# A change to a kernel

A Trainium2 kernel in raw Bass for eight cores. Each change is traced through the code before it is run; then its result is given, and at the end why.

## The reference

~~~python
import jax, jax.numpy as jnp
from jax import lax
import numpy as np
D_MODEL = 2048
BATCH = 8
SEQ = 2048
DEPTH = 1
HEAD_DIM = 128
N_HEADS_SB = 8
N_HEADS_FOX = 8
D_SB = N_HEADS_SB * HEAD_DIM
D_FOX = N_HEADS_FOX * HEAD_DIM
D_FF = -(-8 * D_MODEL // (3 * 256)) * 256
Q_BLOCK = 128
RMS_EPS = 1e-6
SPLIT_SIZES = (D_SB, D_SB, D_SB, D_FOX, D_FOX, D_FOX, N_HEADS_FOX, D_MODEL, D_MODEL)
SPLIT_POINTS = (D_SB, 2 * D_SB, 3 * D_SB,
                3 * D_SB + D_FOX, 3 * D_SB + 2 * D_FOX, 3 * D_SB + 3 * D_FOX,
                3 * D_SB + 3 * D_FOX + N_HEADS_FOX,
                3 * D_SB + 3 * D_FOX + N_HEADS_FOX + D_MODEL)
D_IN = 3 * D_SB + 3 * D_FOX + N_HEADS_FOX + 2 * D_MODEL
kernel_name = "hybrid_stickbreak_forgetting_gated_block"
def rms_norm(x, g):
    xf = x.astype(jnp.float32)
    y = xf * lax.rsqrt(jnp.mean(xf * xf, axis=-1, keepdims=True) + RMS_EPS)
    return (y * g.astype(jnp.float32)).astype(x.dtype)
def split_heads(t, n_heads):
    b, s, _ = t.shape
    return t.reshape(b, s, n_heads, HEAD_DIM).transpose(0, 2, 1, 3)
def merge_heads(t):
    b, h, s, d = t.shape
    return t.transpose(0, 2, 1, 3).reshape(b, s, h * d)
def stick_breaking_block(q_blk, k, v, q_start):
    tq, tk = q_blk.shape[2], k.shape[2]
    z = jnp.einsum("bhqd,bhkd->bhqk", q_blk, k).astype(jnp.float32) * (HEAD_DIM ** -0.5)
    t_idx = q_start + jnp.arange(tq)[:, None]
    s_idx = jnp.arange(tk)[None, :]
    mask = s_idx < t_idx
    log_keep = jnp.where(mask, jax.nn.log_sigmoid(-z), 0.0)
    between = lax.cumsum(log_keep, axis=3, reverse=True) - log_keep
    w = jnp.where(mask, jnp.exp(jax.nn.log_sigmoid(z) + between), 0.0)
    return jnp.einsum("bhqk,bhkd->bhqd", w.astype(v.dtype), v)
def forgetting_block(q_blk, k, v, cum_q, cum_k, q_start):
    tq, tk = q_blk.shape[2], k.shape[2]
    logits = jnp.einsum("bhqd,bhkd->bhqk", q_blk, k).astype(jnp.float32) * (HEAD_DIM ** -0.5)
    logits = logits + cum_q[..., :, None] - cum_k[..., None, :]
    t_idx = q_start + jnp.arange(tq)[:, None]
    s_idx = jnp.arange(tk)[None, :]
    logits = jnp.where(s_idx <= t_idx, logits, -jnp.inf)
    p = jax.nn.softmax(logits, axis=-1)
    return jnp.einsum("bhqk,bhkd->bhqd", p.astype(v.dtype), v)
def token_mixer(u, w_in, b_forget, w_branch_sb, w_branch_fox, w_out):
    s = u.shape[1]
    proj = u @ w_in
    q_sb, k_sb, v_sb, q_fx, k_fx, v_fx, f_logit, g_sb, g_fx = jnp.split(proj, SPLIT_POINTS, axis=-1)
    q_sb, k_sb, v_sb = (split_heads(t, N_HEADS_SB) for t in (q_sb, k_sb, v_sb))
    q_fx, k_fx, v_fx = (split_heads(t, N_HEADS_FOX) for t in (q_fx, k_fx, v_fx))
    log_f = jax.nn.log_sigmoid((f_logit + b_forget).astype(jnp.float32))
    cum = lax.cumsum(log_f.transpose(0, 2, 1), axis=2)
    outs_sb, outs_fx = [], []
    for i in range(s // Q_BLOCK):
        q0, q1 = i * Q_BLOCK, (i + 1) * Q_BLOCK
        outs_sb.append(stick_breaking_block(q_sb[:, :, q0:q1], k_sb[:, :, :q1], v_sb[:, :, :q1], q0))
        outs_fx.append(forgetting_block(q_fx[:, :, q0:q1], k_fx[:, :, :q1], v_fx[:, :, :q1],
                                        cum[:, :, q0:q1], cum[:, :, :q1], q0))
    o_sb = merge_heads(jnp.concatenate(outs_sb, axis=2))
    o_fx = merge_heads(jnp.concatenate(outs_fx, axis=2))
    merged = jax.nn.sigmoid(g_sb) * (o_sb @ w_branch_sb) + jax.nn.sigmoid(g_fx) * (o_fx @ w_branch_fox)
    return merged @ w_out
def swiglu(u, w_gate, w_up, w_down):
    return (jax.nn.silu(u @ w_gate) * (u @ w_up)) @ w_down
def setup_inputs(seed: int = 0) -> dict:
    key = jax.random.key(seed)
    ks = jax.random.split(key, 14)
    f32 = jnp.float32
    def dense(k, fan_in, fan_out):
        return jax.random.normal(k, (DEPTH, fan_in, fan_out), f32) * (fan_in ** -0.5)
    def gain(k):
        return 1.0 + 0.02 * jax.random.normal(k, (DEPTH, D_MODEL), f32)
    return {
        "x": jax.random.normal(ks[0], (BATCH, SEQ, D_MODEL), f32),
        "norm_mix_pre": gain(ks[1]),
        "norm_mix_post": gain(ks[2]),
        "w_in": dense(ks[3], D_MODEL, D_IN),
        "b_forget": 3.0 + 0.1 * jax.random.normal(ks[4], (DEPTH, N_HEADS_FOX), f32),
        "w_branch_sb": dense(ks[5], D_SB, D_MODEL),
        "w_branch_fox": dense(ks[6], D_FOX, D_MODEL),
        "w_out": dense(ks[7], D_MODEL, D_MODEL),
        "norm_ffn_pre": gain(ks[8]),
        "norm_ffn_post": gain(ks[9]),
        "w_ffn_gate": dense(ks[10], D_MODEL, D_FF),
        "w_ffn_up": dense(ks[11], D_MODEL, D_FF),
        "w_ffn_down": dense(ks[12], D_FF, D_MODEL),
    }
def reference(x, norm_mix_pre, norm_mix_post, w_in, b_forget, w_branch_sb, w_branch_fox, w_out,
              norm_ffn_pre, norm_ffn_post, w_ffn_gate, w_ffn_up, w_ffn_down):
    h = x
    for l in range(DEPTH):
        mix = token_mixer(rms_norm(h, norm_mix_pre[l]), w_in[l], b_forget[l],
                          w_branch_sb[l], w_branch_fox[l], w_out[l])
        h = h + rms_norm(mix, norm_mix_post[l])
        ff = swiglu(rms_norm(h, norm_ffn_pre[l]), w_ffn_gate[l], w_ffn_up[l], w_ffn_down[l])
        h = h + rms_norm(ff, norm_ffn_post[l])
    return h
~~~

## The kernel

This version passes the check below. Parts that the changes do not touch are left out, as marked.

~~~python
import numpy as np
import ml_dtypes
from contextlib import ExitStack
import concourse.bass as bass
import concourse.mybir as mybir
from concourse.bass_utils import run_bass_kernel_spmd
F32 = mybir.dt.float32
BF16 = mybir.dt.bfloat16
AF = mybir.ActivationFunctionType
ALU = mybir.AluOpType
D = 2048
S = 2048
# ... lines 13 to 16 left out
KC = D // 128
FC = DFF // 128
NB = S // 128
# ... lines 20 to 26 left out
class Res:
    __slots__ = ("name", "w", "rs")
    def __init__(self, name):
        self.name = name
        self.w = None
        self.rs = {}
# ... lines 33 to 37 left out
class Eng:
    def __init__(self, kb, name):
        self.kb = kb
# ... lines 41 to 46 left out
    def wait(self, ev):
# ... lines 48 to 50 left out
        self.prog.append(("w", sem, val))
        self.waited[sem] = val
    def tick(self):
        if self.count >= EPOCH:
            self.sem = self.kb.new_sem("e_" + self.name)
            self.own_sems.add(self.sem)
# ... lines 57 to 59 left out
    def replay(self, eng):
        for it in self.prog:
            if it[0] == "w":
                eng.wait_ge(it[1], it[2])
            else:
                _, calls, sem, inc = it
# ... lines 66 to 72 left out
class KB:
# ... lines 74 to 82 left out
    def new_sem(self, name):
        self.nsem += 1
        return self.stack.enter_context(self.nc.semaphore(f"{name}_{self.nsem}"))
    def dsem(self, name):
        return DSem(self.new_sem("d_" + name))
# ... lines 88 to 108 left out
    def op(self, E, meth, kw, reads=(), writes=()):
        return self.group(E, [(meth, kw)], reads, writes)
    def group(self, E, calls, reads=(), writes=()):
# ... lines 112 to 119 left out
    def dma(self, Q, ds, out, in_, reads=(), writes=()):
        return self.dma_multi(Q, ds, [(out, in_)], reads, writes)
    def dma_multi(self, Q, ds, pairs, reads=(), writes=()):
        for ev in self._deps(reads, writes):
            Q.wait(ev)
        Q.prog.append(("o", [("dma_start", dict(out=o, in_=i)) for o, i in pairs], ds.sem, 16))
        ds.count += 16 * len(pairs)
        ev = (ds.sem, ds.count)
        self._commit(ev, reads, writes)
        return ev
class Alloc:
    BASE = 16512
    LIMIT = 16512 + 212736
    def __init__(self, nc):
        self.nc = nc
        self.top = self.BASE
# ... lines 136 to 138 left out
    def mark(self):
        return self.top
    def release(self, m):
        keep = []
        for it in self.live:
            (self.dead if it[0] >= m else keep).append(it)
        self.live = keep
        self.top = m
# ... lines 147 to 151 left out
    def register(self, off, end, res):
        for (o, e, r) in self.dead:
            if o < end and off < e:
                evs = list(r.rs.items())
                if r.w is not None:
                    evs.append(r.w)
                for s_, v in evs:
                    if res.rs.get(s_, 0) < v:
                        res.rs[s_] = v
        self.live.append((off, end, res))
    def alloc(self, name, shape, dtype):
        nbytes = int(np.prod(shape[1:])) * (2 if dtype == BF16 else 4)
        off = (self.top + 63) // 64 * 64
        assert off + nbytes <= self.LIMIT, f"SBUF overflow allocating {name}: {off + nbytes - self.LIMIT} over"
        self.top = off + nbytes
# ... lines 167 to 170 left out
class Filler:
    def __init__(self, items, nticks):
        self.items = list(items)
# ... lines 174 to 182 left out
    def burst(self, k):
        for _ in range(k):
            if self.items:
                self.items.pop(0)()
    def flush(self):
        while self.items:
            self.items.pop(0)()
class Slot:
    def __init__(self, kb, name, shape, dtype, dma=False):
        self.t = kb.al.alloc(name, shape, dtype)
        self.r = Res(name)
        kb.al.register(kb.al.last_off, kb.al.last_end, self.r)
        self.ds = kb.dsem(name) if dma else None
        self.kb = kb
        self.name = name
        self.off = kb.al.last_off
    def view(self, shape, dtype):
        kb = self.kb
        kb.al.n += 1
        return kb.nc.alloc_sbuf_tensor_at(f"{self.name}_v{kb.al.n}", shape, dtype, offset=self.off)
class WStream:
    def __init__(self, kb, stage, q):
        self.kb = kb
        self.stage = list(stage)
# ... lines 207 to 212 stand in the diff
        self.nc = 0
        self.nu = 0
    def add(self, src, dst, own=False):
        self.items.append((src, dst, own))
    def queue(self, q):
        self.q = q
        for sl in self.stage:
            sl.ds = self.kb.dsem(sl.name)
    def load(self):
        sl = self.stage[self.turn % len(self.stage)]
        self.turn += 1
        src = self.items[len(self.at)][0]
        self.kb.dma(self.q, sl.ds, sl.t[:, :, :].rearrange("p a b -> p (a b)"),
                    src.rearrange("p a b -> p (a b)"), writes=[sl.r])
        self.at.append(sl)
    def pump(self):
        kb = self.kb
        while self.nc < len(self.items):
            src, dst, own = self.items[self.nc]
            if self.nc >= self.nu + (self.far if own else self.ahead):
                break
# ... lines 234 to 244 stand in the diff
        self.nu += 1
        self.pump()
        return dst
def build_nc(debug=None, upto=99):
    nc = bass.Bass("TRN2", target_bir_lowering=False)
    G = {}
    G["wqkv_t"] = nc.dram_tensor("wqkv_t", [48, 128, KC, 128], F32, kind="ExternalInput").ap()
    G["wf_t"] = nc.dram_tensor("wf_t", [128, KC, 8], F32, kind="ExternalInput").ap()
    G["wg_t"] = nc.dram_tensor("wg_t", [32, 128, KC, 128], F32, kind="ExternalInput").ap()
    G["wb_t"] = nc.dram_tensor("wb_t", [KC, 128, 2 * NH, 128], F32, kind="ExternalInput").ap()
    G["wo_t"] = nc.dram_tensor("wo_t", [16, 128, 4, 512], F32, kind="ExternalInput").ap()
    G["wfg_t"] = nc.dram_tensor("wfg_t", [FC, 128, KC, 128], F32, kind="ExternalInput").ap()
    G["wfu_t"] = nc.dram_tensor("wfu_t", [FC, 128, KC, 128], F32, kind="ExternalInput").ap()
    G["wfd_t"] = nc.dram_tensor("wfd_t", [44, 128, 4, 512], F32, kind="ExternalInput").ap()
    G["bf_d"] = nc.dram_tensor("bfg", [128, 128], F32, kind="ExternalInput").ap()
    G["cbf_d"] = nc.dram_tensor("cbf", [128, 3 * 128], BF16, kind="ExternalInput").ap()
    G["cf_d"] = nc.dram_tensor("cf32", [128, 4 * 128 + 1], F32, kind="ExternalInput").ap()
    G["x"] = nc.dram_tensor("x", [S, D], F32, kind="ExternalInput").ap()
    G["grow"] = nc.dram_tensor("grow", [4, 128, D], F32, kind="ExternalInput").ap()
    G["out"] = nc.dram_tensor("out", [S, D], F32, kind="ExternalOutput").ap()
    G["OTs"] = nc.dram_tensor("OTs", [2 * NH, DH, S], BF16).ap()
    G["Ls"] = nc.dram_tensor("Ls", [NH, NB, 128], F32).ap()
    G["mixs"] = nc.dram_tensor("mixs", [S, D], F32).ap()
    G["hs"] = nc.dram_tensor("hs", [S, D], F32).ap()
    G["u2s"] = nc.dram_tensor("u2s", [S, D], BF16).ap()
    G["ffs"] = nc.dram_tensor("ffs", [S, D], F32).ap()
    G["dbg"] = None
    if debug is not None:
        G["dbg"] = {k: nc.dram_tensor("dbg_" + k, shp, dt, kind="ExternalOutput").ap()
                    for k, (shp, dt) in debug.items()}
    with ExitStack() as top:
        arena = top.enter_context(nc.sbuf_tensor("arena", [128, 212736], mybir.dt.uint8))
        kb = KB(nc, top)
        kb.al = Alloc(nc)
# ... lines 279 to 286 left out
        with nc.Block() as block:
            @block.sync
            def _(e):
                kb.sp.replay(e)
            @block.tensor
            def _(e):
                kb.pe.replay(e)
            @block.scalar
            def _(e):
                kb.act.replay(e)
            @block.vector
            def _(e):
                kb.dve.replay(e)
            @block.gpsimd
            def _(e):
                kb.pool.replay(e)
    return nc
def _emit(nc, kb, banks, pairs, G, upto):
    PE, ACT, DVE, POOL, SP = kb.pe, kb.act, kb.dve, kb.pool, kb.sp
    al = kb.al
# ... lines 307 to 309 left out
    OTs, mixs, hs, ffs, u2s, dbg = G["OTs"], G["mixs"], G["hs"], G["ffs"], G["u2s"], G["dbg"]
    xn, grow, Ls = G["x"], G["grow"], G["Ls"]
    final_events = []
# ... lines 313 to 328 left out
    rst = Slot(kb, "rst", [128, 64], F32)
    wf32 = Slot(kb, "wf32", [128, KC, 8], F32, dma=True)
    wfb = Slot(kb, "wfb", [128, KC, 8], BF16)
    zf = Slot(kb, "zf", [128, 128], F32)
# ... lines 333 to 335 left out
    wst = [Slot(kb, f"wst{i}", [128, KC, 128], F32, dma=True) for i in range(2)]
# ... lines 337 to 354 left out
    def dump(name, src_ap, src_res, dst_ap=None):
        if dbg is None or name not in dbg:
            return
        ds = kb.dsem("dbg" + name)
        ev = kb.dma(SP, ds, dbg[name] if dst_ap is None else dst_ap, src_ap, reads=[src_res])
        final_events.append(ev)
    def finish():
        for ev in final_events:
            SP.wait(ev)
    def mk_qkv(par):
        q_ = Slot(kb, f"qT{par}", [128, S], BF16)
        k_ = Slot(kb, f"kT{par}", [128, S], BF16)
        v_ = Slot(kb, f"V{par}", [128, NB, 128], BF16)
        return (q_, k_, v_)
    m_q = al.mark()
    al.top = al.LIMIT - 6 * S
    qkv = [mk_qkv(0)]
    al.top = m_q
    al.LIMIT -= 6 * S
    NXS = 5
    xs = [Slot(kb, f"xs{i}", [128, D], F32, dma=True) for i in range(NXS)]
# ... lines 376 to 381 stand in the diff
    pb = [banks[0], banks[1]]
    rs1r = [Res(f"rs1_{i}") for i in range(NB)]
    def xload(i):
        kb.dma(SP, xs[i % NXS].ds, xs[i % NXS].t[:, :], xn[i * 128:(i + 1) * 128, :], writes=[xs[i % NXS].r])
    def front_block(i):
        x, u = xs[i % NXS], ut[i % 2]
        kb.op(ACT, "activation", dict(out=sqj.t[:, :], in_=x.t[:, :], func=AF.Square, accum_out=rs1.t[:, i:i + 1]),
              reads=[x.r], writes=[sqj.r, rs1r[i]])
        kb.op(ACT, "activation", dict(out=rs1.t[:, 16 + i:17 + i], in_=rs1.t[:, i:i + 1], func=AF.Ln, scale=1.0 / D,
                                      bias=eps_f), reads=[cf.r], writes=[rs1r[i]])
        kb.op(ACT, "activation", dict(out=rs1.t[:, 32 + i:33 + i], in_=rs1.t[:, 16 + i:17 + i], func=AF.Exp, scale=-0.5),
              writes=[rs1r[i]])
        kb.op(DVE, "scalar_tensor_tensor", dict(out=u.t[:, :], in0=x.t[:, :], scalar=rs1.t[:, 32 + i:33 + i],
                                                in1=g1.t[:, :], op0=ALU.mult, op1=ALU.mult),
# ... lines 396 to 398 left out
    def front_turn(i):
        u = ut[i % 2]
        hf, c0 = i // 8, (i % 8) * 128
        for g in range(2):
            bt, br_ = banks[(2, 3, 6, 7)[2 * (i % 2) + g]]
# ... lines 404 to 408 left out
            src = btb[:, 0:1024].rearrange("p (a b) -> p a b", b=128)
            dst = uTh[hf].t[:, 8 * g:8 * g + 8, c0:c0 + 128]
            if g == 0:
                kb.op(ACT, "activation", dict(out=dst, in_=src, func=AF.Copy), writes=[br_, uTr[i]])
            else:
                kb.op(DVE, "tensor_copy", dict(out=dst, in_=src), writes=[br_, uTg[i]])
    bF, rF = banks[4]
    def f_block(blk):
        calls = [("matmul", dict(out=bF[:, blk:128:NB], lhsT=uTs(k, blk * 128, (blk + 1) * 128),
                                 rhs=wfb.t[:, k, :], start=(k == 0), stop=(k == KC - 1))) for k in range(KC)]
        kb.group(PE, calls, reads=[uTr[blk], uTg[blk], wfb.r], writes=[rF])
    evq = []
    clock = {"t": 0, "row": 0, "step": 0, "defer": False}
    def run_evq(bank=None, before=1 << 30):
        for it in list(evq):
            if it[2] < before and (bank is None or it[0] == bank):
                evq.remove(it)
                it[1]()
    def take_bank(i):
        run_evq(bank=i)
        return banks[i]
    def defer(bank, fn):
        if clock["defer"]:
# ... lines 432 to 437 stand in the diff
                  reads=[bfg.r], writes=[rF, zf.r])
            kb.op(DVE, "tensor_scalar", dict(out=za.t[:, :], in0=zf.t[:, :], scalar1=-1.0, scalar2=None, op0=ALU.mult),
                  reads=[zf.r], writes=[za.r])
            kb.op(DVE, "tensor_tensor", dict(out=zf.t[:, :], in0=zf.t[:, :], in1=za.t[:, :], op=ALU.max),
                  reads=[za.r], writes=[zf.r])
            kb.op(ACT, "activation", dict(out=zf.t[:, :], in_=zf.t[:, :], func=AF.Exp, scale=-1.0), writes=[zf.r])
            kb.op(ACT, "activation", dict(out=zf.t[:, :], in_=zf.t[:, :], func=AF.Ln, bias=ones_f[:, 0:1]),
                  reads=[cf.r], writes=[zf.r])
            kb.op(DVE, "tensor_scalar", dict(out=za.t[:, :], in0=za.t[:, :], scalar1=0.0, scalar2=None, op0=ALU.max),
                  writes=[za.r])
            kb.op(DVE, "tensor_tensor", dict(out=zf.t[:, :], in0=zf.t[:, :], in1=za.t[:, :], op=ALU.add),
                  reads=[za.r], writes=[zf.r])
        def g1_():
            bt, br_ = take_bank(cnt["p"] % 2)
            cnt["p"] += 1
            kb.op(PE, "matmul", dict(out=bt[:, 0:128], lhsT=zf.t[:, :], rhs=tri_f, start=True, stop=True),
                  reads=[zf.r, cf.r], writes=[br_])
            kb.op(DVE, "tensor_copy", dict(out=za.t[:, :], in_=bt[:, 0:128]), writes=[br_, za.r])
            kb.op(PE, "matmul", dict(out=bt[:, 128:256], lhsT=pre_f, rhs=za.t[:, :], start=True, stop=True),
                  reads=[za.r, cf.r], writes=[br_])
            kb.op(DVE, "tensor_copy", dict(out=mx.t[:, 0:1], in_=bt[:, 255:256]), writes=[br_, mx.r])
# ... lines 459 to 463 left out
    def proj_items(par, w3=None):
        qT, kT, V = qkv[par]
        got = {}
        def wsl(j):
            if w3 is not None:
                return w3[j]
            if j not in got:
                got[j] = ws.use()
            return got[j]
        def qk_item(j, dst, tc, sc):
            st_ = {}
            def half(a):
                def f():
                    w = wsl(j)
                    if a == 0:
                        st_["i"] = cnt["p"] % 2
                        st_["b"] = take_bank(st_["i"])
                        cnt["p"] += 1
                    bt, br_ = st_["b"]
                    kb.group(PE, [("matmul", dict(out=bt[:, :], lhsT=w.t[:, k, :],
                                                  rhs=uTs(k, tc * 512, (tc + 1) * 512),
# ... lines 485 to 493 stand in the diff
            st_ = {}
            def half(a):
                def f():
                    w = wsl(2)
                    if a == 0:
                        st_["i"] = cnt["p"] % 2
                        st_["b"] = take_bank(st_["i"])
                        cnt["p"] += 1
                    bt, br_ = st_["b"]
                    calls = []
                    for j in (2 * a, 2 * a + 1):
                        blk = 4 * g + j
                        calls += [("matmul", dict(out=bt[:, j * 128:(j + 1) * 128], lhsT=uTs(k, blk * 128, (blk + 1) * 128),
# ... lines 507 to 523 stand in the diff
            ws.add(wqkv_t[br_ * 24 + j * 8 + h_], wbf[len(ws.items) % 4])
    xload(0)
    kb.dma(SP, g1.ds, g1.t[:, :], grow[0], writes=[g1.r])
# ... lines 527 to 534 stand in the diff
    front_block(0)
    for i in range(NB):
        if i + 1 < NB:
            front_block(i + 1)
# ... lines 539 to 547 stand in the diff
        if i % 4 == 3:
            tc = i // 4
            todo += [lambda b_=b_: f_block(b_) for b_ in range(4 * tc, 4 * tc + 4)]
            todo += kits[2 * tc:2 * tc + 2] + vits[2 * tc:2 * tc + 2] + qits[2 * tc:2 * tc + 2]
# ... lines 552 to 557 stand in the diff
    WTr = [[WT[e].r] + [Res(f"WT{e}_{r}") for r in range(1, 4)] for e in range(2)]
    for e in range(2):
        for r_ in WTr[e][1:]:
            kb.al.register(WT[e].off, WT[e].off + (12 + 4 * e) * 1024, r_)
    Wr = [Slot(kb, f"W{i}", [128, S], BF16, dma=True) for i in range(4)]
# ... lines 563 to 569 stand in the diff
    g0_, gits = gate_items()
    g0_()
    ws.queue(POOL)
    ws.ahead = 2
    kb.op(DVE, "memset", dict(ap=Pr.t[:, :], constant=1.0), writes=[Pr.r])
    kp = [Slot(kb, f"kp{i}", [128, S], F32) for i in range(2)]
    def fox_setup():
        al.release(m_row)
        fx["lg"] = [Slot(kb, f"lg{i}", [128, S], F32) for i in range(2)]
    def loadL(h, part):
        if h >= NH:
            return
        sl = fx["Lhi"] if part else fx["Llo"][h % 2]
        src = Ls[h:h + 1, 8 * part:8 * part + 8, :].rearrange("h b t -> h (b t)").broadcast_to([128, 1024])
        kb.dma(POOL, sl.ds, sl.t[:, :], src, reads=[L_res], writes=[sl.r])
    pieces = []
    for hx in range(2 * NH):
        for i in range(NB - 1, -1, -1):
            n = 128 * (i + 1)
            if n > 1024:
                pieces.append((hx, i, 1024, n, False))
                pieces.append((hx, i, 0, 1024, True))
            else:
                pieces.append((hx, i, 0, n, True))
    G_ = len(pieces)
# ... lines 595 to 601 stand in the diff
        t, rs = zp[g % 2]
        calls = []
        for cc in range(a, b, 512):
            e = min(cc + 512, b)
            dg = e == 128 * (i + 1)
            calls.append(("matmul", dict(out=t[:, cc - a:e - a], lhsT=qT.t[:, i * 128:(i + 1) * 128], rhs=kT.t[:, cc:e],
                                         start=True, stop=True)))
            if dg:
                calls.append(("matmul", dict(out=t[:, e - 128 - a:e - a], lhsT=ident_bf, rhs=msb_bf if hx < NH else mfx_bf,
                                             start=False, stop=True, skip_group_check=True)))
        kb.group(PE, calls, reads=[qT.r, kT.r, cbf.r], writes=rs)
    def turn(hx, i, row):
        c, r = divmod(i, 4)
        e = c % 2
        while any(p[2] == e for p in pvq):
            pvq.pop(0)[1]()
        w, ds = Wr[row % 4], Wr[row % 4].ds
        rd, wr = WrH[row % 4], [WTr[e][r]]
        for ev in kb._deps(rd, wr):
            SP.wait(ev)
        SP.prog.append(("o", [("dma_start_transpose", dict(out=WT[e].t[:, 0:i + 1, r * 128:(r + 1) * 128],
                                                           in_=w.t[:, 0:(i + 1) * 128]))], ds.sem, 16))
        ds.count += 16
        kb._commit((ds.sem, ds.count), rd, wr)
        if r == 0:
            st_ = {}
            for b0 in range(0, 4 * c + 4, 8):
                pvq.append((clock["t"] + LAG, lambda b0=b0: PV(hx, c, b0, st_), e, hx))
    def PV(hx, c, b0, st_):
        e = c % 2
        V = qkv[hx % 2][2]
# ... lines 633 to 649 left out
    def X_sb(g):
# ... lines 651 to 653 left out
        k_, w_, wh = kp[row % 2], Wr[row % 4], WrH[row % 4]
# ... lines 655 to 667 left out
    def X_fox(g):
# ... lines 669 to 671 left out
        row = clock["row"]
        lg, w_, wh = fx["lg"][row % 2], Wr[row % 4], WrH[row % 4]
# ... lines 674 to 676 left out
        kb.op(DVE, "tensor_tensor", dict(out=lg.t[:, a:b], in0=t[:, 0:b - a], in1=L.t[:, 0:b - a], op=ALU.add),
# ... lines 678 to 680 left out
        nm = mx.t[:, p * 8 + 2:p * 8 + 3]
        kb.op(DVE, "tensor_reduce", dict(out=nm, in_=lg.t[:, 0:n], axis=mybir.AxisListType.X, op=ALU.max, negate=True),
              reads=[lg.r], writes=[mxr[p]])
        den = mx.t[:, p * 8 + 3:p * 8 + 4]
        kb.op(ACT, "activation", dict(out=w_.t[:, 0:n], in_=lg.t[:, 0:n], func=AF.Exp, bias=nm, accum_out=den),
              reads=[lg.r, mxr[p]], writes=wh + [dnr[p]])
        if late:
            late.pop(0)()
# ... lines 689 to 695 stand in the diff
        clock["row"] += 1
        if i == 8:
            loadL(h + 1, 1)
        if i == 0:
            loadL(h + 2, 0)
    mxr = [mx.r, Res("mx1")]
    dnr = [Res(f"dn{i}") for i in range(2)]
    rcr = [Res(f"rc{i}") for i in range(2)]
# ... lines 704 to 708 left out
    def pre_gates():
        while any(p[3] < 2 * NH - 1 for p in pvq):
            pvq.pop(0)[1]()
        sv, lim = al.top, al.LIMIT
        al.LIMIT += 6 * S
        al.top = lim
        for s_ in qkv[0]:
            al.kill(s_.r)
        for i in range(6):
            sgT.append(Slot(kb, f"sg{i}", [128, 512], F32))
        al.top, al.LIMIT = sv, lim
    def gate_pre_items(gi):
        st_ = {}
        out_ = []
        for tc in range(2):
            for a in range(2):
                def f(tc=tc, a=a):
                    if not sgT:
                        pre_gates()
                    if tc == 0 and a == 0:
                        st_["w"] = ws.use()
                    w = st_["w"]
                    if a == 0:
                        st_["i"] = cnt["p"] % 2
                        st_["b"] = take_bank(st_["i"])
                        cnt["p"] += 1
                    bt, br_ = st_["b"]
                    kb.group(PE, [("matmul", dict(out=bt[:, :], lhsT=w.t[:, k, :], rhs=uTs(k, tc * 512, (tc + 1) * 512),
                                                  start=(k == 0), stop=(k == KC - 1))) for k in range(8 * a, 8 * a + 8)],
                             reads=[w.r] + uTr[4 * tc:4 * tc + 4] + uTg[4 * tc:4 * tc + 4], writes=[br_])
                    if a == 1:
                        sg = sgT[2 * gi + tc]
                        defer(st_["i"], lambda: kb.op(ACT, "activation", dict(out=sg.t[:, :], in_=bt[:, :], func=AF.Copy),
                                                      writes=[br_, sg.r]))
                out_.append(f)
        return out_
    def new_filler(hx):
        items = []
        if hx + 1 < 2 * NH:
            k_, q_, v_ = proj_items((hx + 1) % 2)
            items = k_ + q_ + v_
# ... lines 750 to 756 stand in the diff
        return Filler(items, 24 * 300 + 17408)
    filler = new_filler(0)
    filler.burst(1)
    Zp(0)
    Zp(1)
    clock["defer"] = True
    for g in range(G_):
        hx = pieces[g][0]
        clock["step"] = g
        if hx == NH and pieces[g][1] == NB - 1 and pieces[g][2]:
            fox_setup()
        if g == 4:
            loadL(0, 1)
            loadL(0, 0)
            loadL(1, 0)
        if hx < NH:
            X_sb(g)
            run_evq(before=g)
        else:
            run_evq(before=g)
            X_fox(g)
        if g + 2 < G_:
# ... lines 779 to 784 left out
        clock["t"] += weight(g)
        if pvq and pvq[0][0] <= clock["t"]:
            pvq.pop(0)[1]()
    filler.flush()
    for f_ in late:
        f_()
    while pvq:
# ... lines 792 to 798 left out
    TH = 1024
    TB = TH // 128
    mix_res = [[Res(f"mix{t}_{n}") for n in range(4)] for t in range(NB)]
    ff_res = [[Res(f"ff{t}_{n}") for n in range(4)] for t in range(NB)]
# ... lines 803 to 808 left out
    al.top = mX
    ws.stage.append(Slot(kb, "wst2", [128, KC, 128], F32, dma=True))
    ws.turn = 2
    ring = wbf + [Slot(kb, f"wbf{4 + i}", [128, KC, 128], BF16) for i in range(2)]
    al.top = mK
    ws.queue(SP)
    ws.ahead = 4
    back = []
    for hf in range(2):
        for c in range(KC + 2):
            back += [wg_t[c + j * KC] for j in range(2) if c < KC] + ([wb_t[c - 2]] if c >= 2 else [])
# ... lines 820 to 824 left out
    for n_, src in enumerate(back):
        if n_ >= 4:
            ws.add(src, ring[n_ % 6])
    def rstd_cols(src, dst, c0, c1, fresh):
        kb.op(ACT, "activation", dict(out=dst.t[:, c0:c1], in_=src, func=AF.Ln, scale=1.0 / D, bias=eps_f),
              reads=[cf.r] + fresh, writes=[dst.r])
        kb.op(ACT, "activation", dict(out=dst.t[:, c0:c1], in_=dst.t[:, c0:c1], func=AF.Exp, scale=-0.5),
              writes=[dst.r])
    def load_grow(i):
        g_ = Slot(kb, f"grow{i}", [128, D], F32, dma=True)
        kb.dma(POOL, g_.ds, g_.t[:, :], grow[i], writes=[g_.r])
# ... lines 836 to 849 stand in the diff
                   writes=[OTh[q].r])
        for s_ in pre:
            kb.op(ACT, "activation", dict(out=s_.t[:, :], in_=s_.t[:, :], func=AF.Sigmoid), writes=[s_.r])
        def tile(c, j, tc):
            return sg[(4 * c + 2 * j + tc) % 12]
        def gate(c, j):
            w = ws.use()
            for tc in range(2):
                bt, br_ = banks[2 * j + tc]
                tsl = (t0 + tc * 512, t0 + (tc + 1) * 512)
                kb.group(PE, [("matmul", dict(out=bt[:, :], lhsT=w.t[:, k, :], rhs=uTs(k, *tsl),
                                              start=(k == 0), stop=(k == KC - 1))) for k in range(KC)],
                         reads=[w.r, uTh[hf].r], writes=[br_])
                s_ = tile(c, j, tc)
# ... lines 864 to 872 stand in the diff
                                                  rhs=OTh[(j * NH + k) // 4].t[:, (j * NH + k) % 4, hsl],
                                                  start=(k == 0), stop=(k == NH - 1))) for k in range(NH)],
# ... lines 875 to 883 stand in the diff
                if c < KC and not (pre and (c, j) in gseq):
                    gate(c, j)
            if c >= 2:
                branch(c - 2)
        filler.flush()
    def evac(hf, tb, n, gt, st, junk, col, dram, res):
        bt, br_ = banks[tb]
        kb.op(DVE, "tensor_tensor", dict(out=st.t[:, :], in0=bt[:, :], in1=gt.t[:, n * 512:(n + 1) * 512], op=ALU.mult),
              reads=[gt.r], writes=[br_, st.r])
        kb.op(ACT, "activation", dict(out=junk.t[:, :], in_=bt[:, :], func=AF.Square,
                                      accum_out=ssum.t[:, col:col + 1]), writes=[br_, junk.r, ssum.r])
        if dram is not None:
            t_ = hf * TB + tb
            kb.dma(ACT, st.ds, dram[t_ * 128:(t_ + 1) * 128, n * 512:(n + 1) * 512], st.t[:, :],
                   reads=[st.r], writes=[res[t_][n]])
    def OUTP(hf, lhs, ng, gt, dram, res, rcol, mid, nchunks=4):
# ... lines 900 to 902 left out
        for n in range(nchunks):
            for g in range(ng):
                w = ws.use()
                for tb in range(TB):
                    bt, br_ = banks[tb]
# ... lines 908 to 920 left out
    def hpass_items(hf, rcol):
# ... lines 922 to 926 left out
        us = kb.dsem("us")
        items = []
        def mk(tb):
            t_ = hf * TB + tb
            rows = slice(t_ * 128, (t_ + 1) * 128)
            def load():
                kb.dma(POOL, hb.ds, hb.t[:, :], mixs[rows, :], reads=mix_res[t_], writes=[hb.r])
                kb.dma(POOL, xb.ds, xb.t[:, :], xn[rows, :], writes=[xb.r])
# ... lines 935 to 947 left out
        for tb in range(TB):
            items += mk(tb)
        return items
    tsem = [kb.dsem(f"tr{i}") for i in range(TB)]
    def load_u2T(hf, tb, u2T, u2Tr):
        t_ = hf * TB + tb
        for ev in kb._deps([u2_res[t_]], [u2Tr[tb]]):
            SP.wait(ev)
        ds = tsem[tb]
        SP.prog.append(("o", [("dma_start_transpose", dict(out=u2T.t[:, :, tb * 128:(tb + 1) * 128],
                                                           in_=u2s[t_ * 128:(t_ + 1) * 128, :]))], ds.sem, 16))
        ds.count += 16
        kb._commit((ds.sem, ds.count), [u2_res[t_]], [u2Tr[tb]])
    def GATEUP(hf, u2T, u2Tr, aT, filler):
        sg = [Slot(kb, f"sg{i}", [128, 512], F32) for i in range(2)]
        for f in range(FC):
            par = 4 * (f % 2)
            w = ws.use()
            for tc in range(2):
                hsl = slice(tc * 512, (tc + 1) * 512)
# ... lines 968 to 973 left out
            for tc in range(2):
                hsl = slice(tc * 512, (tc + 1) * 512)
# ... lines 976 to 983 left out
    def final_items(hf, rcol):
        fb = Slot(kb, "fb", [128, D], F32, dma=True)
        hb = Slot(kb, "fhb", [128, D], F32, dma=True)
        items = []
        def mk(tb):
            t_ = hf * TB + tb
            rows = slice(t_ * 128, (t_ + 1) * 128)
            def load():
                kb.dma(POOL, fb.ds, fb.t[:, :], ffs[rows, :], reads=ff_res[t_], writes=[fb.r])
                kb.dma(POOL, hb.ds, hb.t[:, :], hs[rows, :], reads=[h_res[t_]], writes=[hb.r])
            def work():
                kb.op(DVE, "scalar_tensor_tensor", dict(out=fb.t[:, :], in0=fb.t[:, :], scalar=rst.t[:, rcol + tb:rcol + tb + 1],
                                                        in1=hb.t[:, :], op0=ALU.mult, op1=ALU.add),
                      reads=[rst.r, hb.r], writes=[fb.r])
                final_events.append(kb.dma(POOL, fb.ds, out[rows, :], fb.t[:, :], reads=[fb.r]))
            return [load, work]
        for tb in range(TB):
            items += mk(tb)
        return items
# ... lines 1003 to 1021 stand in the diff
    u2Tr = [u2T.r] + [Res(f"u2T_{i}") for i in range(1, TB)]
# ... lines 1023 to 1029 stand in the diff
            k = (n - 1) * 2 + g // 2
            for tb in ([k] if k < 4 else [4 + 2 * (k - 4), 5 + 2 * (k - 4)]):
                load_u2T(0, tb, u2T, u2Tr)
    al.live.append((merged.off, merged.off + 2 * KC * TH, merged.r))
    OUTP(1, merged, 4, gm, mixs, mix_res, 8, mid1)
    al.release(mF)
    aT = Slot(kb, "aT", [128, FC, TH], BF16)
    mG = al.mark()
    GATEUP(0, u2T, u2Tr, aT, Filler(hpass_items(1, 8), FC))
    al.release(mG)
    gf = load_grow(3)
# ... lines 1041 to 1045 left out
    OUTP(0, aT, 11, gf, ffs, ff_res, 16, mid2)
    al.release(mG)
    GATEUP(1, u2T, u2Tr, aT, Filler(final_items(0, 16), FC))
    al.release(mG)
    gf = load_grow(3)
    for r_ in u2Tr:
        al.kill(r_)
    sv = al.top
    al.top = u2T.off
    wl = [Slot(kb, f"wl{i}", [128, KC, 128], BF16) for i in range(8)]
    al.top = sv
    wl += [Slot(kb, f"wl{8 + i}", [128, KC, 128], BF16) for i in range(3)]
    for i in range(11):
        ws.add(wfd_t[33 + i], wl[i], True)
    def mid3(n, g):
        if n == 2:
            ws.far = 4 + g
    st, junk = OUTP(1, aT, 11, gf, ffs, ff_res, 0, mid3, nchunks=3)
    wls = [ws.use() for _ in range(11)]
    for s_ in ws.stage + ring:
        al.kill(s_.r)
    sv = al.top
# ... lines 1068 to 1080 stand in the diff
    for tb in range(TB):
        if tb + 2 < TB:
            lastload(tb + 2)
        t_ = TB + tb
        rows = slice(t_ * 128, (t_ + 1) * 128)
        f_, h_ = fb[tb % 3], hb[tb % 3]
        bt, br_ = banks[tb]
        kb.group(PE, [("matmul", dict(out=bt[:, :], lhsT=aT.t[:, f, tb * 128:(tb + 1) * 128],
                                      rhs=wls[f // 4].t[:, :, :].rearrange("p a b -> p (a b)")[:, (f % 4) * 512:(f % 4 + 1) * 512],
                                      start=(f == 0), stop=(f == FC - 1))) for f in range(FC)],
                 reads=[aT.r] + [w_.r for w_ in wls], writes=[br_])
# ... lines 1092 to 1098 stand in the diff
        for q in range(2):
# ... lines 1100 to 1107 stand in the diff
    s = np.arange(128)[None, :]
    cb = np.concatenate([
        np.where(s >= j, -1e30, 0.0),
        np.where(s > j, -1e30, 0.0),
        np.eye(128),
    ], axis=1).astype(ml_dtypes.bfloat16)
    before = (j // NB == s // NB) & (j % NB < s % NB)
    cfm = np.concatenate([(j <= s).astype(np.float32), np.ones((128, 128), np.float32),
# ... lines 1116 to 1161 left out
~~~

## The check

Each version is built for the chip and then run in the instruction-level simulator with its race detector on. The run must end, and the outputs must be finite and agree with the reference within bounds. A version can fail by a data race, a semaphore race, a deadlock, NaN or inf, wrong values, a read of memory that it has not written, or a refusal by the build. The simulator fills memory that was never written with NaN and refuses most reads of bytes that still belong to an earlier tile.

## Change 1, to the kernel above

~~~diff
--- before.py
+++ after.py
@@ -207,6 +207,8 @@
         self.q = q
         self.ahead = 1
         self.far = 1
+        self.hold = False
+        self.ce = kb.dve
         self.items = []
         self.at = []
         self.turn = 0
@@ -234,11 +236,11 @@
             if len(self.at) == self.nc:
                 self.load()
             sl = self.at[self.nc]
-            kb.op(kb.dve, "tensor_copy", dict(out=dst.t[:, :, :].rearrange("p a b -> p (a b)"),
+            kb.op(self.ce, "tensor_copy", dict(out=dst.t[:, :, :].rearrange("p a b -> p (a b)"),
                                               in_=sl.t[:, :, :].rearrange("p a b -> p (a b)")),
                   reads=[sl.r], writes=[dst.r])
             self.nc += 1
-        while len(self.at) < min(len(self.items), self.nc + len(self.stage)):
+        while not self.hold and len(self.at) < min(len(self.items), self.nc + len(self.stage)):
             self.load()
     def use(self):
         dst = self.items[self.nu][1]
@@ -376,6 +378,7 @@
     ut = [Slot(kb, f"ut{i}", [128, D], BF16) for i in range(2)]
     g1 = Slot(kb, "g1", [128, D], F32, dma=True)
     sqj = Slot(kb, "sqj", [128, D], BF16)
+    wsx = Slot(kb, "wsx", [128, KC, 128], F32, dma=True)
     rs1 = Slot(kb, "rs1", [128, 64], F32)
     OT_res = [[Res(f"OT{hh}_{c}") for c in range(NCH)] for hh in range(2 * NH)]
     cnt = {"p": 0, "o": 0}
@@ -432,6 +435,12 @@
             evq.append((bank, fn, clock["step"]))
         else:
             fn()
+    def copy_out(bank, dst, src, sc, wr):
+        if clock["defer"]:
+            evq.append((bank, lambda: kb.op(ACT, "activation", dict(out=dst, in_=src, func=AF.Copy, scale=sc), writes=wr),
+                        clock["step"]))
+        else:
+            kb.op(DVE, "tensor_scalar", dict(out=dst, in0=src, scalar1=sc, scalar2=None, op0=ALU.mult), writes=wr)
     def gate_items():
         def g0():
             kb.op(DVE, "tensor_tensor", dict(out=zf.t[:, :], in0=bF[:, 0:128], in1=bfg.t[:, :], op=ALU.add),
@@ -485,9 +494,7 @@
                                                   start=(k == 0), stop=(k == KC - 1))) for k in range(8 * a, 8 * a + 8)],
                              reads=[w.r] + uTr[4 * tc:4 * tc + 4] + uTg[4 * tc:4 * tc + 4], writes=[br_])
                     if a == 1:
-                        defer(st_["i"], lambda: kb.op(ACT, "activation", dict(
-                            out=dst.t[:, tc * 512:(tc + 1) * 512], in_=bt[:, :], func=AF.Copy, scale=sc),
-                            writes=[br_, dst.r]))
+                        copy_out(st_["i"], dst.t[:, tc * 512:(tc + 1) * 512], bt[:, :], sc, [br_, dst.r])
                 return f
             return [half(0), half(1)]
         def v_item(g):
@@ -507,17 +514,17 @@
                                                   rhs=w.t[:, k, :], start=(k == 0), stop=(k == KC - 1))) for k in range(KC)]
                     kb.group(PE, calls, reads=[w.r] + uTr[4 * g:4 * g + 4] + uTg[4 * g:4 * g + 4], writes=[br_])
                     if a == 1:
-                        defer(st_["i"], lambda: kb.op(ACT, "activation", dict(
-                            out=V.t[:, 4 * g:4 * g + 4, :].rearrange("p a b -> p (a b)"), in_=bt[:, :],
-                            func=AF.Copy), writes=[br_, V.r]))
+                        copy_out(st_["i"], V.t[:, 4 * g:4 * g + 4, :].rearrange("p a b -> p (a b)"), bt[:, :], 1.0,
+                                 [br_, V.r])
                 return f
             return [half(0), half(1)]
         kits = sum([qk_item(0, kT, tc, 1.0) for tc in range(NCH)], [])
         qits = sum([qk_item(1, qT, tc, SCALE) for tc in range(NCH)], [])
         vits = sum([v_item(g) for g in range(NCH)], [])
         return kits, qits, vits
-    ws = WStream(kb, wst, SP)
+    ws = WStream(kb, wst + [wsx], SP)
     ws.ahead = 3
+    ws.hold = True
     for hh in range(2 * NH):
         br_, h_ = divmod(hh, NH)
         for j in (1, 0, 2):
@@ -527,8 +534,13 @@
     for i in range(1, 4):
         xload(i)
     small_loads()
-    ws.load()
-    ws.load()
+    for _ in range(3):
+        ws.load()
+    ws.stage.pop()
+    ws.turn = 0
+    ws.ce = POOL
+    ws.pump()
+    ws.ce = DVE
     xload(4)
     kits = qits = vits = None
     todo = []
@@ -539,9 +551,11 @@
         front_turn(i)
         if i == 2:
             kb.op(DVE, "tensor_copy", dict(out=wfb.t[:, :, :], in_=wf32.t[:, :, :]), reads=[wf32.r], writes=[wfb.r])
+            ws.ahead = 0
+            kits, qits, vits = proj_items(0, [ws.use() for _ in range(3)])
+        if i == 11:
+            ws.hold = False
             ws.pump()
-            ws.ahead = 1
-            kits, qits, vits = proj_items(0, [ws.use() for _ in range(3)])
         for it in todo[:3]:
             it()
         del todo[:3]
@@ -552,6 +566,7 @@
     for it in todo:
         it()
     al.release(m_q)
+    Ost = [Slot(kb, f"Ost{i}", [128, 512], BF16, dma=True) for i in range(2)]
     qkv.append(mk_qkv(1))
     WT1 = Slot(kb, "WT1", [128, 16, 512], BF16)
     WT = [WT0, WT1]
@@ -563,7 +578,6 @@
     WrH = [[w_.r, Res(f"W{i}h")] for i, w_ in enumerate(Wr)]
     for i, w_ in enumerate(Wr):
         kb.al.register(w_.off, w_.off + 2 * S, WrH[i][1])
-    Ost = [Slot(kb, f"Ost{i}", [128, 512], BF16, dma=True) for i in range(2)]
     fx = {"Lhi": Slot(kb, "Lhi", [128, 1024], F32, dma=True),
           "Llo": [Slot(kb, f"Llo{i}", [128, 1024], F32, dma=True) for i in range(2)]}
     m_row = al.mark()
@@ -595,7 +609,7 @@
     zp = [pairs[1], pairs[2]]
     pvq = []
     late = []
-    LAG = 5000
+    LAG = 6500
     def Zp(g):
         hx, i, a, b, last = pieces[g]
         qT, kT, V = qkv[hx % 2]
@@ -689,7 +703,7 @@
         def norm(row=row, den=den, p=p, n=n, w_=w_, wh=wh, hx=hx, i=i):
             rc = mx.t[:, p * 8 + 4:p * 8 + 5]
             kb.op(DVE, "reciprocal", dict(out=rc, in_=den), reads=[dnr[p]], writes=[rcr[p]])
-            kb.op(DVE, "tensor_scalar", dict(out=w_.t[:, 0:n], in0=w_.t[:, 0:n], scalar1=rc, scalar2=None, op0=ALU.mult),
+            kb.op(ACT, "activation", dict(out=w_.t[:, 0:n], in_=w_.t[:, 0:n], func=AF.Copy, scale=rc),
                   reads=[rcr[p]], writes=wh)
             turn(hx, i, row)
         late.append(norm)
@@ -750,7 +764,7 @@
         else:
             items = [lambda: None] * 4 + sum([gate_pre_items(gi) for gi in range(3)], [])
         if hx == 0:
-            items[2:2] = gits
+            items[8:8] = gits
         if hx == 2 * NH - 2:
             for n_, (c, j) in enumerate(gseq + [(1, 1)]):
                 ws.add(wg_t[c + j * KC], wbf[n_])
@@ -836,14 +850,10 @@
         return g_
     def P5(hf, merged, OTh, filler, pre):
         t0 = hf * TH
-        sv = al.top
-        al.top = al.LIMIT - 12 * 2048
-        sg = list(pre)
-        low = [Slot(kb, f"sg{6 + i}", [128, 512], F32) for i in range(6)]
-        if not sg:
-            sg = [Slot(kb, f"sg{i}", [128, 512], F32) for i in range(6)]
-        sg += low
-        al.top = sv
+        al.top = mS
+        sgb = [Slot(kb, f"sg{6 + i}", [128, 512], F32) for i in range(6)]
+        al.top = al.LIMIT - 6 * S
+        sg = (list(pre) or [Slot(kb, f"sg{i}", [128, 512], F32) for i in range(6)]) + sgb
         for q in range(4):
             kb.dma(POOL, OTh[q].ds, OTh[q].t[:, :, :], OTs[4 * q:4 * q + 4, :, t0:t0 + TH].rearrange("h p t -> p h t"),
                    reads=[OT_res[hh][2 * hf + i] for hh in range(4 * q, 4 * q + 4) for i in range(2)],
@@ -864,9 +874,9 @@
                 kb.op(ACT, "activation", dict(out=s_.t[:, :], in_=bt[:, :], func=AF.Sigmoid), writes=[br_, s_.r])
         def branch(c):
             w = ws.use()
-            for tc in range(2):
-                hsl = slice(tc * 512, (tc + 1) * 512)
-                for j in range(2):
+            for j in range(2):
+                for tc in range(2):
+                    hsl = slice(tc * 512, (tc + 1) * 512)
                     bt, br_ = banks[4 + 2 * j + tc]
                     s_ = tile(c, j, tc)
                     kb.group(PE, [("matmul", dict(out=bt[:, :], lhsT=w.t[:, j * NH + k, :],
@@ -875,9 +885,10 @@
                              reads=[w.r, OTh[2 * j].r, OTh[2 * j + 1].r], writes=[br_])
                     kb.op(DVE, "tensor_tensor", dict(out=s_.t[:, :], in0=bt[:, :], in1=s_.t[:, :],
                                                      op=ALU.mult), writes=[br_, s_.r])
-                s0, s1 = tile(c, 0, tc), tile(c, 1, tc)
-                kb.op(POOL, "tensor_tensor", dict(out=merged.t[:, c, hsl], in0=s0.t[:, :], in1=s1.t[:, :],
-                                                  op=ALU.add), reads=[s0.r, s1.r], writes=[merged.r])
+                    if j == 1:
+                        s0 = tile(c, 0, tc)
+                        kb.op(POOL, "tensor_tensor", dict(out=merged.t[:, c, hsl], in0=s0.t[:, :], in1=s_.t[:, :],
+                                                          op=ALU.add), reads=[s0.r, s_.r], writes=[merged.r])
             filler.tick()
         for c in range(KC + 2):
             for j in range(2):
@@ -1003,19 +1014,23 @@
     def nomid(n, g):
         return None
     merged = Slot(kb, "merged", [128, KC, TH], BF16)
-    OTh = [Slot(kb, f"OTh{q}", [128, 4, TH], BF16, dma=True) for q in range(4)]
-    mB = al.mark()
+    OT3 = Slot(kb, "OTh3", [128, 4, TH], BF16, dma=True)
+    mS = al.mark()
+    al.top += 6 * S
+    OTh = [Slot(kb, f"OTh{q}", [128, 4, TH], BF16, dma=True) for q in range(3)] + [OT3]
+    assert al.top <= al.LIMIT - 6 * S
     ws.pump()
     P5(0, merged, OTh, nofill, sgT)
-    al.release(mB)
+    al.release(mS)
+    al.top = al.LIMIT - 6 * S
     gm = load_grow(1)
+    al.top = mS
     OUTP(0, merged, 4, gm, mixs, mix_res, 0, nomid)
-    al.release(mB)
+    al.release(mS)
     al.kill(uTh[0].r)
     al.top = uTh[0].off
     fill = Filler(hpass_items(0, 0), KC)
     assert al.top <= uTh[1].off
-    al.top = mB
     P5(1, merged, OTh, fill, [])
     al.release(uTh[0].off)
     u2T = Slot(kb, "u2T", [128, KC, TH], BF16)
@@ -1023,7 +1038,7 @@
     for r_ in u2Tr[1:]:
         kb.al.register(u2T.off, u2T.off + 2 * KC * TH, r_)
     mF = al.mark()
-    al.top = mB
+    al.top = mS
     gm = load_grow(1)
     def mid1(n, g):
         if n >= 1 and g in (0, 2) and n < 4:
@@ -1068,13 +1083,17 @@
     al.top = ws.stage[0].off
     fb = [Slot(kb, f"zf{i}", [128, D], F32, dma=True) for i in range(3)]
     hb = [Slot(kb, f"zh{i}", [128, D], F32, dma=True) for i in range(3)]
+    fq = [[s_.r, Res(f"zf{i}q")] for i, s_ in enumerate(fb)]
+    for s_, q_ in zip(fb, fq):
+        al.register(s_.off, s_.off + 4 * D, q_[1])
+    fds = [kb.dsem(f"zq{i}") for i in range(3)]
     assert al.top <= uTh[0].off
     al.top = sv
     def lastload(tb):
         t_ = TB + tb
         rows = slice(t_ * 128, (t_ + 1) * 128)
         f_, h_ = fb[tb % 3], hb[tb % 3]
-        kb.dma(SP, f_.ds, f_.t[:, 0:1536], ffs[rows, 0:1536], reads=ff_res[t_][0:3], writes=[f_.r])
+        kb.dma(SP, f_.ds, f_.t[:, 0:1536], ffs[rows, 0:1536], reads=ff_res[t_][0:3], writes=fq[tb % 3])
         kb.dma(SP, h_.ds, h_.t[:, :], hs[rows, :], reads=[h_res[t_]], writes=[h_.r])
     lastload(0)
     lastload(1)
@@ -1092,7 +1111,7 @@
         kb.op(ACT, "activation", dict(out=junk.t[:, :], in_=bt[:, :], func=AF.Square,
                                       accum_out=ssum.t[:, tb * 4 + 3:tb * 4 + 4]), writes=[br_, junk.r, ssum.r])
         kb.op(DVE, "tensor_tensor", dict(out=f_.t[:, 1536:2048], in0=bt[:, :], in1=gf.t[:, 1536:2048], op=ALU.mult),
-              reads=[gf.r], writes=[br_, f_.r])
+              reads=[gf.r], writes=[br_, fq[tb % 3][1]])
         kb.op(DVE, "tensor_reduce", dict(out=rst.t[:, 48:49], in_=ssum.t[:, tb * 4:tb * 4 + 4],
                                          axis=mybir.AxisListType.X, op=ALU.add), reads=[ssum.r], writes=[rst.r])
         rstd_cols(rst.t[:, 48:49], rst, 49, 50, [])
@@ -1100,8 +1119,9 @@
             qs = slice(q * 1024, (q + 1) * 1024)
             kb.op(DVE, "scalar_tensor_tensor", dict(out=f_.t[:, qs], in0=f_.t[:, qs], scalar=rst.t[:, 49:50],
                                                     in1=h_.t[:, qs], op0=ALU.mult, op1=ALU.add),
-                  reads=[rst.r, h_.r], writes=[f_.r])
-            final_events.append(kb.dma(ACT if q else SP, f_.ds, out[rows, qs], f_.t[:, qs], reads=[f_.r]))
+                  reads=[rst.r, h_.r], writes=[fq[tb % 3][q]])
+            final_events.append(kb.dma(ACT if q else SP, fds[tb % 3] if q else f_.ds, out[rows, qs], f_.t[:, qs],
+                                       reads=[fq[tb % 3][q]]))
     finish()
 def _consts():
     j = np.arange(128)[:, None]
~~~

### Trace

1. The diff, hunk by hunk.
 - WStream gains `hold` and `ce`. `pump` casts on `self.ce`, and its prefetch loop is skipped while `hold` is set.
 - `wsx` (16·128·4 = 8192 B) is a third fp32 stage above `m_q`.
 - `copy_out` replaces `defer` for q, k and v: DVE when not deferring, ACT when deferring.
 - Start-up: three loads, stage popped, `turn = 0`, casts on POOL. At i == 2 `ahead = 0`; at i == 11 `hold` is cleared.
 - `Ost` is allocated before `mk_qkv(1)`.
 - `LAG` goes from 5000 to 6500.
 - `norm` scales W on ACT.
 - `items[2:2] = gits` becomes `items[8:8] = gits`.
 - P5: sg slots and OTh are re-placed around `mS`, and the branch loops are swapped.
 - OUTP(0): `gm` moves to `al.LIMIT - 6 * S`.
 - Tail: `fq` splits the fb resources and `fds` adds semaphores.

2. Weight stream. The loads fill wst0, wst1 and wsx, so `at` has 3 entries. `pump` with ahead = 3 casts items 0, 1, 2 into wbf[0..2] on POOL and stops at nc = 3 >= 0 + 3. POOL copies SBUF to SBUF here, which is legal. At i == 2 the three uses bring nu to 3; each pump breaks because 3 >= nu + 0, and hold blocks loading. At i == 11 `len(self.at)` = 3 < 3 + 2, so items 3 and 4 go to wst0 and wst1, whose `writes=[sl.r]` waits for the POOL reads. Later `use` for item 3 raises nu to 4 before its pump, so with ahead = 2 it casts items 3, 4, 5 before returning. Every dst is written before use. `wsx` goes dead at `al.release(m_q)` with its POOL read recorded, so its successors wait. Its 8 KiB of space cannot be summed from the printed lines.

3. `copy_out`. Does a late-bound name leak into the lambda? dst, src, sc and wr are arguments, bound per call. DVE `tensor_scalar` reads one PSUM source and writes bf16 SBUF, which is legal, and `[br_, dst.r]` orders it against PE and ACT.

4. `norm` on ACT. `scale=rc` is a [128,1] operand; the Trainium skill's ScalarE page allows a per-partition pointer scale. The reciprocal of row r+2 on DVE must wait for the ACT read of row r; `reads=[rcr[p]]` records it. The transpose in `turn` depends on `wh`, now written by ACT. Closed.

5. `LAG`. Can V be overwritten before a delayed PV is emitted? The head total is 24·300 + 17408 = 24608 clock units. The last PVs of hx fall due about 6500 units into hx+1, while V items begin after 16 of 24 items, near 16400. Reuse of WT[e] drains pvq first. Closed.

6. The `gits` move. `gate_items` makes items whose first, `g1_`, begins the prefix sums of the forget gates; `L_res` and `Ls` belong to that chain, and `g0_()` alone stops at zf. The readers are fixed: `if g == 4:` runs `loadL(0, 1)`, `loadL(0, 0)`, `loadL(1, 0)`, each a DMA from `Ls` with `reads=[L_res]`. Such a dependency only sees a write already emitted. So is `Ls` written, in emission order, before g == 4?
 The filler for hx = 0 has 24 items plus gits (lines 459 to 463 leave room for little more than the `Ls` DMA), spread over 24608 units, which is the exact sum of 24 pieces at columns + 300. Pieces 0 to 3 are i = 15 (1024 and 1024 columns) and i = 14 (896 and 1024), weighing 1324 + 1324 + 1196 + 1324 = 5168. With about 26 items the pace is one per 946 units, so 5 items by then, plus `filler.burst(1)`: about 6 popped before g == 4.
 Formerly gits sat at index 2, inside those 6. Now index 8 needs nine pops: about 7570 units after the burst, during piece 5 or 6.

7. Can something else force it? The tick body is left out, but reaching index 8 in 5168 units would need roughly 38 items, and the printed burst is only 1. `filler.flush()` belongs to later places. At g == 4 `L_res.w` is therefore still None, and the POOL queue gets the DMA with no wait on a writer. The later store to `Ls` waits for these reads, so the order is definite: read first, then write. It is not a two-way race. `Ls` is internal DRAM with no earlier writer, so Lhi, Llo[0] and Llo[1] receive bytes never written. Heads 0 and 1 of the second branch would add them in `X_fox`; Lhi for head 1 is loaded later, but Llo[1] is not reloaded before head 1.

8. P5 space. mS is merged end + 8192; OTh ends at mS + 12288 + 24576, which is old mB + 12288. The assert is thus mB <= LIMIT − 24576, the old bound of the low sg block. sgb fills mS to mS + 12288 exactly. OTh[0..2] become dead at `al.release(mS)` yet are reused in P5(1): do OUTP(0)'s st and junk reach past 12288 B? Their sizes are in left-out lines, so this stays undecided. `dead` keeps the Res objects, so later tiles see P5(1)'s reads. `gm` at LIMIT − 12288 takes 8192 B over sg slots already released.

9. Branch order: the add runs at j == 1, after both products of that tc, with reads on both. Tail: `lastload` writes both of `fq`, the q = 1 half waits for that and for the 1536:2048 write through fq[1], and the next load waits for both stores on separate semaphores. Closed.

10. Weighing. The prefetch of `Ls` at g == 4 is now expected ahead of the items that produce it, on every schedule, since it is program emission order. The OUTP overlap is only a possibility. The filler's unseen tick is the one reservation. The forecast is a read of never-written DRAM, which the simulator's NaN fill would expose.

Verdict before the run: it reads memory that it has not written, or goes out of bounds (chance of passing: 12 in 100).

### Result

The version produced NaN or inf.

~~~text
NonfiniteError: Ls has 131072 nan elements, 100%
~~~

## Trying a fix

Step 6 found it. One `loadL` broadcasts 1024 columns of `Ls` over 128 partitions: 131072 elements, 100% NaN, so none was yet written. The printed `if g == 4:` must follow `gits`, now at index 8. Moving the loads keeps the change's placement.

~~~diff
--- before.py
+++ after.py
@@ -780,5 +780,5 @@
         if hx == NH and pieces[g][1] == NB - 1 and pieces[g][2]:
             fox_setup()
-        if g == 4:
+        if g == 24:
             loadL(0, 1)
             loadL(0, 0)
~~~

Head 0 has 24 pieces, and the Zp(24) emitted at g == 22 needs the q items, which stand behind gits. So L_res likely has its writer by g == 24, while the first X_fox comes only at g == 192. No space or count changes. The doubt that remains is step 8: OUTP's unprinted slots may pass 12288 bytes and meet OTh, and the space for wsx is not summed. Chance of passing: 81 in 100.

The patched version passed the check.

The pass confirms that the loads came too early and that `if g == 24:` puts them behind the store of `Ls`; the patched version was not run on a chip. It cures the fault and keeps the whole change, giving up only the early issue of three loads. That the gate items are emitted by then rests on left-out lines of the filler and of the loop. Putting `gits` back at index 2 should also do, at the cost of that hunk (not run).

## Why change 1 failed

The rule is the code's: `_deps` can only wait for a write already emitted. In the passing kernel `items[2:2] = gits` protected these lines, since the gate items were popped before `if g == 4:`. The message does not name the load; `loadL(0, 1)`, the first emitted, is the likely one.

The fault is not the simulator's alone: on a chip the same program reads `Ls` before its store, so `Lhi`, `Llo[0]` and `Llo[1]` get whatever bytes that DRAM held before (not run).

The trace in hindsight. The forecast was right. Step 6 decided it, by comparing the pops released before `if g == 4:` with index 8; step 7 followed the missing writer to never-written DRAM. Steps 6 and 7 rested on left-out lines for the weight of a piece, the filler's tick, the number of gate items and the store; the NaN result bears the estimate out. Step 8's doubt about `st` and `junk` over `OTh` rests on unseen sizes; the patched version keeps those lines, so its pass settles that doubt in the simulator only.

To carry over. When items of an interleaved work list are moved later, count the pops up to every fixed step that reads what they produce, because a dependency recorded at emission cannot wait for a write emitted afterwards.
